# A change to a kernel

A Trainium2 kernel in Tile for eight cores. Each change is traced through the code before it is run; then its result is given, and at the end why.

## The inputs

From the reference program:

~~~python
D_MODEL = 1024
BATCH = 1
SEQ = 256
DEPTH = 4
N_MIXERS = 3
EPS = 1e-6
D_FF = 2816
MLSTM_HEADS = 4
MLSTM_DH = D_MODEL // MLSTM_HEADS
MLSTM_CHUNK = 64
CONV_WIDTH = 4
MLSTM_F_BIAS = 3.0
FOX_HEADS = 8
FOX_DH = D_MODEL // FOX_HEADS
Q_BLOCK = 128
FOX_F_BIAS = 2.0
GLA_HEADS = 4
GLA_DK_TOTAL = D_MODEL // 2
GLA_DK = GLA_DK_TOTAL // GLA_HEADS
GLA_DV = D_MODEL // GLA_HEADS
GLA_RANK = 16
GLA_TAU = 16.0
GLA_CHUNK = 64
N_A = (DEPTH + 2) // 3
N_B = (DEPTH + 1) // 3
N_C = DEPTH // 3
kernel_name = "hybrid_mlstm_fox_gla_macaron"
_drawn_inputs = setup_float32
def setup_float32(seed: int = 0) -> dict:
    key = jax.random.key(0)
    ks = jax.random.split(key, 24)
    D, F = D_MODEL, D_FF
    nrm = lambda k, shape, fan_in: jax.random.normal(k, shape, jnp.float32) * fan_in ** -0.5
    gain = lambda k, shape: 1.0 + 0.02 * jax.random.normal(k, shape, jnp.float32)
    small = lambda k, shape: 0.01 * jax.random.normal(k, shape, jnp.float32)
    mlstm_b = jnp.concatenate([small(ks[6], (N_A, MLSTM_HEADS)),
                               MLSTM_F_BIAS + 0.1 * jax.random.normal(ks[7], (N_A, MLSTM_HEADS), jnp.float32)], axis=-1)
    return {
        "x": jax.random.normal(ks[0], (BATCH, SEQ, D), jnp.float32),
        "norm_w": gain(ks[1], (DEPTH, 3, D)),
        "ffn_w_in": nrm(ks[2], (DEPTH, 2, D, 2 * F), D),
        "ffn_w_out": nrm(ks[3], (DEPTH, 2, F, D), F),
        "mlstm_w_in": nrm(ks[4], (N_A, D, 4 * D + 2 * MLSTM_HEADS), D),
        "mlstm_b_gate": mlstm_b,
        "mlstm_conv_w": nrm(ks[8], (N_A, CONV_WIDTH, 2 * D), CONV_WIDTH),
        "mlstm_norm_w": gain(ks[9], (N_A, D)),
        "mlstm_w_out": nrm(ks[10], (N_A, D, D), D),
        "fox_w_in": nrm(ks[11], (N_B, D, 4 * D + FOX_HEADS), D),
        "fox_b_f": FOX_F_BIAS + 0.1 * jax.random.normal(ks[12], (N_B, FOX_HEADS), jnp.float32),
        "fox_qk_norm": gain(ks[13], (N_B, 2, FOX_DH)),
        "fox_w_out": nrm(ks[14], (N_B, D, D), D),
        "gla_w_in": nrm(ks[15], (N_C, D, 2 * GLA_DK_TOTAL + 2 * D + GLA_RANK), D),
        "gla_w_gate_up": nrm(ks[16], (N_C, GLA_RANK, GLA_DK_TOTAL), GLA_RANK),
        "gla_b_gate": small(ks[17], (N_C, GLA_DK_TOTAL)),
        "gla_norm_w": gain(ks[18], (N_C, D)),
        "gla_w_out": nrm(ks[19], (N_C, D, D), D),
        "final_norm_w": gain(ks[20], (D,)),
    }
def setup_float32(seed=0):
    import zlib
    import numpy as np
    out = dict(_drawn_inputs(seed))
    spreads = {}
    factors = {'mlstm_norm_w': 3.292,
     'fox_b_f': 43.216,
     'fox_qk_norm': 8.0,
     'gla_b_gate': 8.0,
     'gla_norm_w': 20.52,
     'final_norm_w': 8.782}
    for name, (base, spread) in spreads.items():
        noise = np.random.default_rng([zlib.crc32(name.encode()), seed]).standard_normal(out[name].shape)
        drawn = base * np.exp(spread * noise) if base else spread * noise
        out[name] = __import__('jax').numpy.asarray(drawn.astype(out[name].dtype))
    for name, factor in factors.items():
        out[name] = (out[name] * factor).astype(out[name].dtype)
    return out
def setup_inputs():
    return {k: jnp.asarray(v).astype(jnp.bfloat16) for k, v in setup_float32(0).items()}
~~~

## The kernel

This version passes the check below. Parts that the changes do not touch are left out, as marked.

~~~python
from collections import deque
import concourse.bass as bass
from concourse import mybir
AX = ("core_a", "core_b", "hbm")
BF = mybir.dt.bfloat16
F32 = mybir.dt.float32
H16 = mybir.dt.float16
I32 = mybir.dt.int32
U8 = mybir.dt.uint8
ALU = mybir.AluOpType
ACTF = mybir.ActivationFunctionType
P = 128
NK = 8
D = 1024
FS = 352
GROUPS = [list(range(8))]
EPS = 1e-6
NEG = -1.0e30
FEED = 2
LAG = 1.0
LAT = 0.13
XCHG = 2.4
WINDOW = 0.2
PE = "pe"
LN_C = (0.98745544, -0.40841666, 0.11464399)
def input_shard_spec():
    return {
        "ffn_w_out": (None, None, AX, None),
        "mlstm_w_out": (None, AX, None),
        "fox_w_out": (None, AX, None),
        "gla_w_out": (None, AX, None),
        "mlstm_norm_w": (None, AX),
        "gla_norm_w": (None, AX),
    }
class Fiber:
    def __init__(self, gen, s, clock):
        self.gen, self.s, self.clock, self.end = gen, s, clock, clock
        self.done, self.on, self.pe = False, None, False
class Engine:
    def __init__(self, kern, eng, kind):
        self.kern, self.eng, self.kind = kern, eng, kind
    def __getattr__(self, name):
        fn = getattr(self.eng, name)
        def call(*args, **kw):
            out = args[0] if args else kw.get("out")
            n = 1
            for d in (kw["rhs"] if "rhs" in kw else out).shape[1:]:
                n *= d
            if self.kind == "pe":
                t = 0.00053 * max(n, 40)
                if "lhsT" in kw and kw["lhsT"].dtype == F32:
                    t *= 4
            elif self.kind == "dve":
                t = 0.075 + 0.00104 * n
            else:
                t = 0.13 + 0.0009 * n
            self.kern.spend(self.kind, t)
            return fn(*args, **kw)
        return call
class Kern:
    def __init__(self, tc, ins, out):
        self.tc, self.nc, self.ins, self.out = tc, tc.nc, ins, out
        self.s = 0
        self.trig = None
        self.pending = deque()
        self.cursub = [0, 0]
        self.fibers, self.chores, self.cur = [], deque(), Fiber(None, 0, 0.0)
        self.phase = [0.0, 0.1]
        self.free = {"pe": 0.0, "dve": 0.0, "act": 0.0}
        nc = tc.nc
        self.v, self.a, self.pe = Engine(self, nc.vector, "dve"), Engine(self, nc.scalar, "act"), Engine(self, nc.tensor, "pe")
    def spend(self, kind, t):
        at = max(self.cur.clock, self.free[kind])
        self.free[kind] = at + t
        self.cur.end = max(self.cur.end, at + t)
    def spawn(self, gen):
        f = Fiber(gen, self.s, self.cur.clock)
        self.fibers.append(f)
        return f
    def drive(self):
        while self.fibers:
            ready = [(max(f.clock, self.free["pe"]) if f.pe else f.clock, f) for f in self.fibers if f.on is None]
            now = min(t for t, f in ready) + WINDOW
            f = min((f for t, f in ready if t <= now), key=lambda f: self.phase[f.s])
            while self.chores and self.chores[0][0] <= f.clock:
                t, fn = self.chores.popleft()
                self.cur = Fiber(None, 0, f.clock)
                fn()
            self.cur, self.s = f, f.s
            r = next(f.gen, None)
            f.pe = False
            if r is None:
                f.done = True
                f.clock = max(f.clock, f.end + LAT)
                self.fibers.remove(f)
                for w in self.fibers:
                    if w.on is f:
                        w.on, w.clock = None, max(w.clock, f.clock)
            elif isinstance(r, Fiber):
                if r.done:
                    f.clock = max(f.clock, r.clock)
                else:
                    f.on = r
            elif r == PE:
                f.clock, f.pe = max(f.clock, f.end), True
            else:
                f.clock = max(f.clock, f.end + r)
        while self.chores:
            self.chores.popleft()[1]()
    def chore(self, delay, fn):
        self.chores.append((self.cur.clock + delay, fn))
    def dep(self, a, b, sync=False):
        kind = mybir.DependencyClass.Sync if sync else mybir.DependencyClass.NoSync
        self.tc.add_manual_dep(
            a, b.name, mybir.DependencyInfo(kind, mybir.DependencyReason.DATA), reason="order"
        )
    def ps(self, tag, shape=(P, 512), dt=F32):
        return self.pools[self.s, tag].tile(list(shape), dt, tag=f"{tag}{self.s}", name=f"{tag}{self.s}")
    def sm(self, n=1, dt=F32, tag="sm"):
        return self.small.tile([P, n], dt, tag=f"{tag}{n}_{self.s}", name=f"{tag}{n}_{self.s}")
    def wt(self, shape, dt, tag):
        return self.wk.tile(list(shape), dt, tag=f"{tag}{self.s}", name=f"{tag}{self.s}")
    def rsqrt16(self, x, n=1):
        v = self.v
        y = self.sm(n, I32, "rsy")
        v.tensor_scalar(y[:], x[:].bitcast(I32), -0.5, float(0x5F3759DF), op0=ALU.mult, op1=ALU.add)
        yield LAT
        cur = y[:].bitcast(F32)
        for it, c in ((0, 3.0), (1, 12.0)):
            t = self.sm(n, F32, f"rst{it}")
            if n == 1:
                v.scalar_tensor_tensor(t[:], cur, cur, x[:], op0=ALU.mult, op1=ALU.mult)
                yield LAT
            else:
                v.tensor_tensor(t[:], cur, cur, op=ALU.mult)
                yield LAT
                v.tensor_tensor(t[:], t[:], x[:], op=ALU.mult)
                yield LAT
            yn = self.sm(n, F32, f"rsv{it}")
            v.scalar_tensor_tensor(yn[:], t[:], c, cur, op0=ALU.subtract, op1=ALU.mult)
            yield LAT
            cur = yn[:]
        return yn
    def transpose_to(self, src_list, dt=H16, tag="misc"):
        nc = self.nc
        pt = self.ps(tag, (P, 1024), dt)
        ident = self.id_h if dt == H16 else self.id_b
        for i, s in enumerate(src_list):
            w = s.shape[1]
            self.pe.transpose(pt[:w, i * P:(i + 1) * P], s, ident[:])
        return pt
    def wload(self, out, in_):
        ins = self.nc.sync.dma_start(out=out, in_=in_)
        if self.gate is not None:
            self.dep(ins.ins, self.gate, sync=True)
            self.gate = None
        return ins
    def feed(self, n, sub=None, after=None):
        self.gate = after
        while self.pending:
            if sub is not None:
                if self.pending[0][0] > sub:
                    break
            elif n <= 0 or self.pending[0][0] > min(self.cursub) + 3:
                break
            n -= 1
            self.pending.popleft()[1]()
        self.gate = None
    def exchange(self, src, dst, last, ready_after, **pat):
        with self.tc.collective(replica_groups=GROUPS, shared_outs=[dst[:]], sems=1, stream=f"s{self.s}") as cc:
            if ready_after is not None:
                self.dep(cc.barrier_signals[0], ready_after)
            (recv,) = cc.sems
            inc = cc.remote_dma_broadcast_einops(dst[:], src[:], remote_sem=recv, **pat)
            t = cc.last_trigger.ins
            if self.trig is not None:
                self.dep(t, self.trig)
            self.trig = t
            cc.wait_inc(recv, inc, acquire=[dst[:]])
        self.feed(FEED, after=last.ins)
    def gather(self, src, dst, last, ready_after=None):
        self.exchange(src, dst, last, ready_after, repeat="R p f -> S p R f")
    def alltoall(self, src, dst, last, ready_after=None):
        self.exchange(src, dst, last, ready_after, rearrange="R p S f -> S p R f")
    def constants(self):
        nc, c = self.nc, self.const
        self.pid = nc.sync.partition_id()
        self.pid_a = nc.scalar.partition_id()
        self.own_v = nc.vector.partition_id() % 2
        self.ones_f = c.tile([P, P], F32, name="ones_f")
        nc.gpsimd.memset(self.ones_f[:], 1.0)
        self.zeros_f = c.tile([P, P], F32, name="zeros_f")
        nc.gpsimd.memset(self.zeros_f[:], 0.0)
        self.id_f = c.tile([P, P], F32, name="id_f")
        nc.gpsimd.affine_select(self.id_f[:], self.ones_f[:], [[-1, P]], ALU.is_equal, 0.0, base=0, channel_multiplier=1)
        self.ones_h = c.tile([P, P], H16, name="ones_h")
        nc.gpsimd.memset(self.ones_h[:], 1.0)
        self.id_h = c.tile([P, P], H16, name="id_h")
        nc.gpsimd.tensor_copy(self.id_h[:], self.id_f[:])
        self.id_b = c.tile([P, P], BF, name="id_b")
        nc.gpsimd.tensor_copy(self.id_b[:], self.id_f[:])
        self.up_f = c.tile([P, P], F32, name="up_f")
        nc.gpsimd.affine_select(self.up_f[:], self.ones_f[:], [[1, P]], ALU.is_ge, 0.0, base=0, channel_multiplier=-1)
        self.up_m1 = c.tile([P, P], F32, name="up_m1")
        nc.gpsimd.tensor_scalar(self.up_m1[:], self.up_f[:], -1.0, None, op0=ALU.add)
        self.mask_st = c.tile([P, P], F32, name="mask_st")
        nc.gpsimd.affine_select(self.mask_st[:], self.zeros_f[:], [[1, P]], ALU.is_ge, NEG, base=0, channel_multiplier=-1)
        self.mask_ts = c.tile([P, 2 * P], F32, name="mask_ts")
        nc.gpsimd.memset(self.mask_ts[:, 0:P], 0.0)
        nc.gpsimd.affine_select(self.mask_ts[:, P:], self.zeros_f[:], [[-1, P]], ALU.is_ge, NEG, base=0, channel_multiplier=1)
        self.up_u8 = c.tile([P, P], U8, name="up_u8")
        nc.gpsimd.tensor_copy(self.up_u8[:], self.up_f[:])
        ins = self.ins
        rows = c.tile([96, P], BF, name="nrows")
        nc.scalar.dma_start(out=rows[:], in_=ins["norm_w"].rearrange("l i (k p) -> (l i k) p", p=P))
        self.nw = c.tile([P, 12, NK], F32, name="nw")
        self.s = 0
        pt = self.ps("misc", (P, 1024), BF)
        self.pe.transpose(pt[:, 0:96], rows[:], self.id_b[0:96, 0:96])
        nc.vector.tensor_copy(self.nw[:].rearrange("p a k -> p (a k)"), pt[:, 0:96])
        self.pending.append((10, self.load_final))
    def load_final(self):
        self.fw = self.const.tile([P, D], BF, name="fw")
        self.wload(self.fw[:], self.ins["final_norm_w"][:].unsqueeze(0).broadcast_to([P, D]))
    def start_load(self):
        nc, x = self.nc, self.ins["x"]
        self.res, self.G = [None, None], [None, None]
        self.xr = [self.wk.tile([P, D], BF, tag=f"tq{s}", name=f"xr{s}") for s in range(2)]
        self.xo = self.const.tile([P, 2, P], BF, name="xo")
        nc.sync.dma_start(out=self.xr[0][:], in_=x[0, 0:P, :])
        for _ in range(2):
            self.pending.popleft()[1]()
        nc.sync.dma_start(out=self.xr[1][:], in_=x[0, P:2 * P, :])
        self.feed(0, sub=0)
        nc.sync.dma_start(
            out=self.xo[:], in_=x[0, :, bass.ds(self.pid * P, P)].rearrange("(s p) c -> p s c", p=P)
        )
        for _ in range(8):
            self.pending.popleft()[1]()
    def start(self, s):
        nc = self.nc
        g = self.gp.tile([P, NK, P], H16, tag=f"G{s}", name=f"G{s}")
        pt = self.transpose_to([self.xr[s][:, k * P:(k + 1) * P] for k in range(NK)], BF)
        self.v.tensor_copy(g[:].rearrange("p k r -> p (k r)"), pt[:])
        self.G[s] = g
        yield LAT
    def own_columns(self, s):
        pt = self.transpose_to([self.xo[:, s, :]], BF)
        r = self.resp.tile([P, P], F32, tag=f"res{s}", name=f"res{s}")
        self.a.copy(r[:], pt[:, 0:P])
        self.res[s] = r
    def scaled(self, s, sub):
        nc = self.nc
        G = self.G[s]
        Gw = self.wt([P, NK, P], H16, "Gw")
        for k in range(0, NK, 2):
            self.v.tensor_scalar(Gw[:, k, :], G[:, k, :], self.nw[:, sub, k:k + 1], None, op0=ALU.mult)
            self.a.activation(Gw[:, k + 1, :], G[:, k + 1, :], ACTF.Copy, scale=self.nw[:, sub, k + 1:k + 2])
        pg = self.ps("misc")
        for k in range(NK):
            self.pe.matmul(pg[:, 0:P], lhsT=G[:, k, :], rhs=G[:, k, :], start=k == 0, stop=k == NK - 1)
        return Gw, pg
    def half_r(self, pg, R):
        junk = self.f128.tile([P, P], F32, tag="f128", name="junk")
        ss = self.sm(1, F32, "ssx")
        self.v.scalar_tensor_tensor(
            junk[:], pg[:, 0:P], float(D) * EPS, self.id_f[:], op0=ALU.add, op1=ALU.mult, accum_out=ss[:]
        )
        R["ss"] = ss
        yield LAT
        R["rh"] = yield from self.rsqrt16(ss)
        R["r"] = self.full_r(R["rh"])
    def full_r(self, rh):
        r = self.sm(1, F32, "r")
        self.v.tensor_scalar(r[:], rh[:], 2.0, None, op0=ALU.mult)
        return r
    def project_out(self, s, yT, wout):
# ... lines 278 to 281 left out
        for hf in range(2):
# ... lines 283 to 286 left out
            if hf == 0:
                self.v.tensor_copy(flat[:, 0:512], po[:])
            else:
                last = self.a.copy(flat[:, 512:1024], po[:])
        if self.res[s] is None:
            self.own_columns(s)
        yield LAT
        rc = self.gp.tile([P, NK, P], H16, tag=f"R{s}", name=f"R{s}")
# ... lines 295 to 310 left out
        g = self.gp.tile([P, NK, P], H16, tag=f"G{s}", name=f"G{s}")
        self.gather(pay, g, last, self.mark[s])
        if self.cursub[s] != 11:
            new = self.resp.tile([P, P], F32, tag=f"res{s}", name=f"res{s}")
# ... lines 315 to 319 left out
    def finish_last(self, s):
        nc = self.nc
        flat = self.G[s][:].rearrange("p k c -> p (k c)")
        junk = self.wt([P, D], H16, "Gw")
        ss = self.sm(1, F32, "ss")
        self.a.activation(junk[:], flat, ACTF.Square, accum_out=ss[:])
        ms = self.sm(1, F32, "ms")
        self.v.tensor_scalar(ms[:], ss[:], 0.25, 0.25 * D * EPS, op0=ALU.mult, op1=ALU.add)
        r = yield from self.rsqrt16(ms)
        o = self.wt([P, D], BF, "part")
        self.v.scalar_tensor_tensor(o[:], flat, r[:], self.fw[:], op0=ALU.mult, op1=ALU.mult)
        nc.sync.dma_start(out=self.out[0, s * P:(s + 1) * P, :], in_=o[:])
        yield LAT
    def load_ffn(self, sub):
        l, i = sub // 3, (sub % 3) // 2
        w_in, w_out = self.ins["ffn_w_in"], self.ins["ffn_w_out"]
        W = {"in": [], "out": []}
        def load_in(k):
            t = self.wp.tile([P, 2, 2, FS], BF, tag=f"wi{k}", name=f"wi{k}")
            src = w_in[l, i, 2 * k * P:(2 * k + 2) * P, :].rearrange("(k p) (g f) -> p k g f", p=P, g=2)
            for kk in range(2):
                self.wload(t[:, kk, :, :], src[:, kk, :, bass.ds(self.pid * FS, FS)])
                W["in"].append(t[:, kk, :, :])
        def load_out(k, kk):
            t = self.wp.tile([P, D], BF, tag=f"wo{k}", name=f"wo{k}")
            self.wload(t[:kk, :], w_out[l, i, k * P:k * P + kk, :])
            W["out"].append(t[:kk, :])
        for k in range(NK // 2):
            self.pending.append((sub, lambda k=k: load_in(k)))
        for k, kk in ((0, P), (1, P), (2, FS - 2 * P)):
            self.pending.append((sub, lambda k=k, kk=kk: load_out(k, kk)))
        return W
    def ffn(self, s, sub, W):
        nc = self.nc
        Gw, pgram = self.scaled(s, sub)
        R = {}
        yield LAT
        rf = self.spawn(self.half_r(pgram, R))
        pg, pu = self.ps("gu"), self.ps("gu")
        def proj(g, pp):
            for k in range(NK):
                if sub == 0 and g == 0:
                    self.cur.clock = max(self.cur.clock, 2.0 + 0.55 * k)
                self.pe.matmul(pp[:, 0:FS], lhsT=Gw[:, k, :], rhs=W["in"][k][:, g, :], start=k == 0, stop=k == NK - 1)
                if k % 2:
                    yield LAT
        yield from proj(0, pg)
        h = self.wt([P, FS], H16, "fh")
        m = self.wt([P, FS], F32, "fm")
        def gate():
            yield rf
            rh = R["rh"]
            r4 = self.sm(1, F32, "r4")
            self.v.tensor_tensor(r4[:], rh[:], rh[:], op=ALU.mult)
            t = self.wt([P, FS], F32, "ft")
            self.a.activation(t[:], pg[:, 0:FS], ACTF.Tanh, scale=rh[:])
            yield LAT
            self.v.scalar_tensor_tensor(m[:], t[:], 1.0, pg[:, 0:FS], op0=ALU.add, op1=ALU.mult)
            R["r4"] = r4
            yield LAT
        gf = self.spawn(gate())
        yield from proj(1, pu)
        yield gf
        self.v.scalar_tensor_tensor(h[:], m[:], R["r4"][:], pu[:, 0:FS], op0=ALU.mult, op1=ALU.mult)
        yield LAT
        cuts = ((0, P), (P, P), (2 * P, FS - 2 * P))
        pt = self.transpose_to([h[:, a:a + w] for a, w in cuts])
        yield LAT
        hT = self.wt([P, 3, P], H16, "hT")
        self.v.tensor_copy(hT[:, 0:2, :].rearrange("p k r -> p (k r)"), pt[:, 0:2 * P])
        self.a.copy(hT[0:96, 2, :], pt[0:96, 2 * P:3 * P])
        yield LAT
        yield from self.project_out(s, [hT[:w, i, :] for i, (a, w) in enumerate(cuts)], W["out"])
    def log_sig_neg(self, x, bias=None, n=1):
        v, a = self.v, self.a
        new = (lambda tag: self.sm(1, F32, tag)) if n == 1 else (
            lambda tag: self.f128.tile([P, n], F32, tag="f128", name=tag))
        ab, e, mn = new("lsa"), new("lse"), new("lsm")
        if bias is None:
            v.scalar_tensor_tensor(ab[:], x, -1.0, x, op0=ALU.mult, op1=ALU.max)
            v.tensor_scalar(mn[:], x, 0.0, None, op0=ALU.min)
            yield LAT
        else:
            a.activation(ab[:], x, ACTF.Abs, bias=bias[:])
            v.tensor_scalar(mn[:], x, bias[:], 0.0, op0=ALU.add, op1=ALU.min)
        a.activation(e[:], ab[:], ACTF.Exp, scale=-1.0)
        yield LAT
        t0, t1, y = new("lst"), new("lsu"), new("lsy")
        v.tensor_scalar(t0[:], e[:], LN_C[2], LN_C[1], op0=ALU.mult, op1=ALU.add)
        yield LAT
# ... lines 410 to 419 left out
        if n == 1:
            out = self.small.tile([P, 1], F32, tag=f"nlf{self.s}", name=f"nlf{self.s}")
        else:
            out = new("lso")
        v.tensor_tensor(out[:], p[:], q[:], op=ALU.add)
        yield LAT
        return out
    def row_bc(self, r):
        nc = self.nc
        dg = self.b128.tile([P, P], H16, tag="b128", name="rdg")
        self.v.tensor_scalar(dg[:], self.id_h[:], r[:], None, op0=ALU.mult)
        yield LAT
        pb = self.ps("misc")
        self.pe.matmul(pb[:, 0:P], lhsT=self.ones_h[:], rhs=dg[:], start=True, stop=True)
        yield LAT
        rb = self.f128.tile([P, P], F32, tag="f128", name="rbc")
        self.a.copy(rb[:], pb[:, 0:P])
        yield LAT
        return rb
    def mixer_out(self, s, y, W):
        nc = self.nc
        pt = self.transpose_to([y[:]])
        yield LAT
        yT = self.wt([P, P], H16, "yT")
        if "on" in W:
            self.v.tensor_scalar(yT[:], pt[:, 0:P], W["on"][:], None, op0=ALU.mult)
        else:
            self.v.tensor_copy(yT[:], pt[:, 0:P])
        yield LAT
        yield from self.project_out(s, [yT[:]], [W["out"][:]])
    def load_wout(self, W, name, wsrc, nsrc=None):
        W["out"] = self.mw.tile([P, D], BF, name=name)
        self.wload(W["out"][:], wsrc)
        if nsrc is not None:
            nb = self.mw.tile([P, 1], BF, name=name + "n")
            self.nc.sync.dma_start(out=nb[:], in_=nsrc.unsqueeze(1))
            W["on"] = self.mw.tile([P, 1], F32, name=name + "nf")
            self.chore(8.0, lambda: self.v.tensor_copy(W["on"][:], nb[:]))
    def conv_taps(self):
        nc = self.nc
        h2 = (self.pid_a // 2) * 256
        cr = self.const.tile([4, 2, 2, 256], BF, name="mlcr")
        self.cd = [self.const.tile([P, 16, P], BF, name=f"mlcd{j}") for j in range(2)]
        cwf = self.const.tile([P, 32], F32, name="mlcwf")
        for j in range(2):
            nc.scalar.dma_start(
                out=cr[:, j, :, :],
                in_=self.ins["mlstm_conv_w"][j].rearrange("t (g c) -> t g c", g=2)[:, :, bass.ds(h2, 256)],
            )
        def taps():
            pt = self.ps("misc", (P, 1024), BF)
            for j in range(2):
                for m in range(4):
                    nc.tensor.transpose(
                        pt[:, j * 16 + m * 4:j * 16 + m * 4 + 4],
                        cr[:, j, m // 2, (m % 2) * P:(m % 2 + 1) * P], self.id_b[0:4, 0:4],
                    )
            self.v.tensor_copy(cwf[:], pt[:, 0:32])
        def diag(j, i):
            self.v.tensor_scalar(self.cd[j][:, i, :], self.id_h[:], cwf[:, j * 16 + i:j * 16 + i + 1], None, op0=ALU.mult)
        self.chore(1.0, taps)
        for j in range(2):
            for i in range(16):
                self.chore(1.2 + 0.3 * i + 5.0 * j, lambda j=j, i=i: diag(j, i))
    def load_mlstm(self, sub):
        nc, ins, pid = self.nc, self.ins, self.pid
        j = sub // 9
        wi = ins["mlstm_w_in"]
        h2 = (pid // 2) * 256
        W = {"qkv": [], "st": [], "cd": self.cd[j]}
        src = wi[j].rearrange("(k p) n -> p k n", p=P)
        def smalls():
            gt = self.mw.tile([P, NK, 2], BF, name="mlg")
            for t in range(2):
                nc.sync.dma_start(out=gt[:, :, t:t + 1], in_=src[:, :, bass.ds(4096 + 4 * t + pid // 2, 1)])
            W["g"] = gt
            bg = self.mw.tile([P, 2], BF, name="mlb")
            for t in range(2):
                nc.sync.dma_start(
                    out=bg[:, t:t + 1],
                    in_=ins["mlstm_b_gate"][j:j + 1, bass.ds(4 * t + pid // 2, 1)].broadcast_to([P, 1]),
                )
            W["b"] = self.mw.tile([P, 2], F32, name="mlbf")
            self.chore(8.0, lambda: self.v.tensor_copy(W["b"][:], bg[:]))
            W["QK"] = self.mw.tile([P, 4, 3 + 256], H16, name="mlQK")
            W["va"] = [self.mw.tile([P, 257], H16, name=f"mlva{s}") for s in range(2)]
            def prep():
                self.v.memset(W["QK"][:, :, 0:3], 0.0)
                for s in range(2):
                    self.v.memset(W["va"][s][:, 256:257], 1.0)
            self.chore(8.0, prep)
        def load_k(k):
            t = self.mw.tile([P, 768], BF, name=f"mlqkv{k}")
            qk = wi[j, k * P:(k + 1) * P, 0:3072].rearrange("p (g f) -> p g f", g=3)
            self.wload(t[:].rearrange("p (g f) -> p g f", g=3), qk[:, :, bass.ds(h2, 256)])
            W["qkv"].append(t)
        def load_o():
            t = self.mw.tile([P, NK, P], BF, name="mlo")
            self.wload(t[:], src[:, :, bass.ds(3072 + pid * P, P)])
            W["o"] = t
        self.pending.append((sub, smalls))
        for k in range(NK):
            self.pending.append((sub, lambda k=k: load_k(k)))
        self.pending.append((sub, load_o))
        self.pending.append((sub, lambda: self.load_wout(W, "mlwo", ins["mlstm_w_out"][j], ins["mlstm_norm_w"][j])))
        return W
    def mlstm(self, s, sub, W):
        nc = self.nc
        v, a, pe = self.v, self.a, self.pe
        Gw, pgram = self.scaled(s, sub)
        pgt = self.ps("misc")
        for k in range(NK):
            pe.matmul(pgt[:, 0:2], lhsT=Gw[:, k, :], rhs=W["g"][:, k, :], start=k == 0, stop=k == NK - 1)
        prev = W["st"][0] if s else None
        R, S = {}, {}
        W["st"].append(S)
        yield LAT
        rf = self.spawn(self.half_r(pgram, R))
        def rows():
            yield rf
            R["rb"] = yield from self.row_bc(R["r"])
        bf = self.spawn(rows())
        def gates():
# ... lines 543 to 546 left out
            gi = gt[:, 0:1]
            nlf = yield from self.log_sig_neg(gt[:, 1:2])
            rg = self.f128.tile([P, P], F32, tag="f128", name="rg")
            v.tensor_scalar(rg[:], self.up_f[:], nlf[:], None, op0=ALU.mult)
            yield LAT
            rg2 = self.f128.tile([P, P], F32, tag="f128", name="rg2")
            v.scalar_tensor_tensor(rg2[:], self.id_f[:], gi, rg[:], op0=ALU.mult, op1=ALU.add)
            pa = self.ps("misc")
            pe.matmul(pa[:, P:P + 1], lhsT=self.up_f[:], rhs=nlf[:], start=True, stop=True)
            if not s:
                pe.matmul(pa[:, P + 1:P + 2], lhsT=self.ones_f[:], rhs=nlf[:], start=True, stop=True)
            yield LAT
# ... lines 559 to 565 left out
            M = self.wt([P, P], F32, "M")
            v.tensor_tensor_scan(M[:], self.zeros_f[:], pa[:, 0:P], prev["Mp"][:] if s else 0.0, op0=ALU.add, op1=ALU.max)
            if not s:
                S["ap"] = self.small.tile([P, 1], F32, tag="mlap", name="mlap")
                v.tensor_tensor(S["ap"][:], acol[:], nb[:, 1:2], op=ALU.subtract)
                S["Mp"] = self.small.tile([P, 1], F32, tag="mlMp", name="mlMp")
            yield LAT
            T = self.f128.tile([P, P], F32, tag="f128", name="T")
            v.tensor_tensor(T[:], self.mask_st[:], M[:], op=ALU.subtract)
            if not s:
                v.tensor_tensor(S["Mp"][:], M[:, P - 1:P], nb[:, 1:2], op=ALU.subtract)
            R["blocks"] = []
            if s:
                Dp = self.f128.tile([P, P], F32, tag="f128", name="Dp")
# ... lines 580 to 582 left out
            Dt = self.f128.tile([P, P], F32, tag="f128", name="Dt")
            a.activation(Dt[:], T[:], ACTF.Exp, bias=acol[:])
            R["blocks"].append((S, Dt))
            junk = self.f128.tile([P, P], F32, tag="f128", name="junk")
# ... lines 587 to 593 left out
        for m in range(4):
            for k in range(NK):
                pe.matmul(pqk[:, m * P:(m + 1) * P], lhsT=W["qkv"][k][:, m * P:(m + 1) * P], rhs=Gw[:, k, :], start=k == 0, stop=k == NK - 1)
                if k % 4 == 3:
                    yield PE
        def values():
            prow = self.ps("gu")
            for k in range(NK):
                pe.matmul(prow[:, 0:256], lhsT=Gw[:, k, :], rhs=W["qkv"][k][:, 512:768], start=k == 0, stop=k == NK - 1)
                if k % 4 == 3:
                    yield PE
            va = S["va"] = W["va"][s]
            a.activation(va[:, 0:256], prow[:, 0:256], ACTF.Copy, scale=R["r"][:])
            for k in range(NK):
                pe.matmul(prow[:, 256:384], lhsT=Gw[:, k, :], rhs=W["o"][:, k, :], start=k == 0, stop=k == NK - 1)
            yield LAT
            to = self.f128.tile([P, P], F32, tag="f128", name="to")
            a.activation(to[:], prow[:, 256:384], ACTF.Tanh, scale=R["rh"][:])
            yield LAT
            t1 = R["t1"] = self.f128.tile([P, P], F32, tag="f128", name="t1")
# ... lines 614 to 639 left out
        psc = self.ps("misc")
        for i, st in enumerate(([prev] if s else []) + [S]):
            for m in range(2):
                pe.matmul(psc[:, i * P:(i + 1) * P], lhsT=st["qk"][:, 2 + m, :], rhs=qk[:, m, :], start=m == 0, stop=m == 1)
# ... lines 644 to 646 left out
        for i, (st, dd) in enumerate(R["blocks"]):
            pt = self.b128.tile([P, P], H16, tag="b128", name="Pt")
# ... lines 649 to 663 left out
        dm = self.sm(1, F32, "dm")
        v.tensor_scalar(dm[:], den[:], R["emt"][:], 1.0e17, op0=ALU.max, op1=ALU.min)
        yield LAT
        d2 = self.sm(1, F32, "d2")
# ... lines 668 to 671 left out
        yield LAT
        cc = yield from self.rsqrt16(ms)
        y = self.wt([P, P], H16, "y")
        v.scalar_tensor_tensor(y[:], R["t1"][:], cc[:], pn[:, bass.ds(self.own_v * P, P)], op0=ALU.mult, op1=ALU.mult)
        yield LAT
        yield from self.mixer_out(s, y, W)
    def load_fox(self, sub):
        nc, ins, pid = self.nc, self.ins, self.pid
        wi = ins["fox_w_in"][0]
        W = {"w": [], "st": []}
        def smalls():
            ft = self.mw.tile([P, NK, 1], BF, name="fxg")
            nc.sync.dma_start(out=ft[:], in_=wi.rearrange("(k p) n -> p k n", p=P)[:, :, bass.ds(4096 + pid, 1)])
            W["g"] = ft
            bb = self.mw.tile([P, 1], BF, name="fxb")
            nc.sync.dma_start(out=bb[:], in_=ins["fox_b_f"][0:1, bass.ds(pid, 1)].broadcast_to([P, 1]))
            W["b"] = self.mw.tile([P, 1], F32, name="fxbf")
            qn = self.mw.tile([P, 2], BF, name="fxqn")
            nc.sync.dma_start(out=qn[:], in_=ins["fox_qk_norm"][0].rearrange("t p -> p t"))
            W["qn"] = self.mw.tile([P, 2], F32, name="fxqnf")
            W["kT"] = self.mw.tile([P, 2 * P], H16, name="fxkT")
            def prep():
                self.v.tensor_copy(W["b"][:], bb[:])
                self.v.tensor_scalar(W["qn"][:, 0:1], qn[:, 0:1], 0.5 * float(P) ** -0.5, None, op0=ALU.mult)
                self.v.tensor_scalar(W["qn"][:, 1:2], qn[:, 1:2], 0.5, None, op0=ALU.mult)
            self.chore(8.0, prep)
        def load_k(k):
            t = self.mw.tile([P, 512], BF, name=f"fx{k}")
            src = wi[k * P:(k + 1) * P, 0:4096].rearrange("p (g f) -> p g f", g=4)
            self.wload(t[:].rearrange("p (g f) -> p g f", g=4), src[:, :, bass.ds(pid * P, P)])
            W["w"].append(t)
        self.pending.append((sub, smalls))
        for k in range(NK):
            self.pending.append((sub, lambda k=k: load_k(k)))
        self.pending.append((sub, lambda: self.load_wout(W, "fxo", ins["fox_w_out"][0])))
        return W
    def fox(self, s, sub, W):
        nc = self.nc
        v, a, pe = self.v, self.a, self.pe
        Gw, pgram = self.scaled(s, sub)
        pgt = self.ps("misc")
        for k in range(NK):
            pe.matmul(pgt[:, 0:1], lhsT=Gw[:, k, :], rhs=W["g"][:, k, :], start=k == 0, stop=k == NK - 1)
        yield LAT
        R, S = {}, {}
        W["st"].append(S)
        rf = self.spawn(self.half_r(pgram, R))
        def gates():
            yield rf
            gf = self.sm(1, F32, "gf")
            v.scalar_tensor_tensor(gf[:], pgt[:, 0:1], R["r"][:], W["b"][:], op0=ALU.mult, op1=ALU.add)
            yield LAT
            nlf = yield from self.log_sig_neg(gf[:])
            lhn = S["lhn"] = self.wt([P, P], F32, "lhn")
            v.tensor_scalar(lhn[:], self.ones_f[:], nlf[:], None, op0=ALU.mult)
            yield LAT
        gf = self.spawn(gates())
        pa = self.ps("gu")
        for k in range(NK):
            pe.matmul(pa[:, 0:256], lhsT=Gw[:, k, :], rhs=W["w"][k][:, 0:256], start=k == 0, stop=k == NK - 1)
            if k % 4 == 3:
                yield PE
        def values():
            pb = self.ps("gu")
            for k in range(NK):
                pe.matmul(pb[:, 0:256], lhsT=Gw[:, k, :], rhs=W["w"][k][:, 256:512], start=k == 0, stop=k == NK - 1)
                if k % 4 == 3:
                    yield PE
            yield rf
            va = S["va"] = self.wt([P, P], H16, "fv")
            a.activation(va[:], pb[:, 0:P], ACTF.Copy, scale=R["r"][:])
            yield LAT
            to = R["to"] = self.f128.tile([P, P], F32, tag="f128", name="to")
# ... lines 745 to 756 left out
        yield LAT
        rq = yield from self.rsqrt16(ms, 2)
        qkn = self.wt([P, 2, P], H16, "qkn")
        v.tensor_scalar(qkn[:, 0, :], pa[:, 0:P], rq[:, 0:1], None, op0=ALU.mult)
# ... lines 761 to 764 left out
        qT = self.b128.tile([P, P], H16, tag="b128", name="fqT")
# ... lines 766 to 776 left out
        L = self.wt([P, 2 * P], F32, "L")
# ... lines 778 to 790 left out
        PT = self.wt([P, 2 * P], H16, "PT")
# ... lines 792 to 799 left out
        tg = self.f128.tile([P, P], F32, tag="f128", name="t1")
        v.tensor_scalar(tg[:], R["to"][:], 1.0, cr[:], op0=ALU.add, op1=ALU.mult)
# ... lines 802 to 804 left out
        yield LAT
        yield from self.mixer_out(s, y, W)
    def load_gla(self, sub):
        nc, ins, pid = self.nc, self.ins, self.pid
# ... lines 809 to 811 left out
        W = {"qk": [], "st": [], "AT": []}
        def smalls():
            gl = self.mw.tile([P, NK, 16], BF, name="glg")
            nc.sync.dma_start(out=gl[:], in_=wr[:, :, 3072:3088])
            W["glr"] = gl
            W["up"] = self.mw.tile([16, P], BF, name="glup")
            nc.sync.dma_start(out=W["up"][:], in_=ins["gla_w_gate_up"][0][:, bass.ds(hd, P)])
            bb = self.mw.tile([P, 1], BF, name="glb")
            nc.sync.dma_start(out=bb[:], in_=ins["gla_b_gate"][0:1, bass.ds(hd, P)].rearrange("a p -> p a"))
            W["b"] = self.mw.tile([P, 1], F32, name="glbf")
            W["AT"] = [self.mw.tile([P, P], H16, name=f"glAT{s}") for s in range(2)]
            def prep():
                self.v.tensor_copy(W["b"][:], bb[:])
                for s in range(2):
                    self.v.memset(W["AT"][s][:], 0.0)
            self.chore(8.0, prep)
        def load_k(k):
            rows = wi[k * P:(k + 1) * P, :]
            t = self.mw.tile([P, 256], BF, name=f"gl{k}")
            self.wload(t[:].rearrange("p (g f) -> p g f", g=2), rows[:, 0:1024].rearrange("p (g f) -> p g f", g=2)[:, :, bass.ds(hd, P)])
            W["qk"].append(t)
        def load_v(k):
            if not k:
                W["v"] = self.mw.tile([P, NK, 256], BF, name="glv")
            self.wload(W["v"][:, 4 * k:4 * k + 4, :], wr[:, 4 * k:4 * k + 4, bass.ds(1024 + (pid // 2) * 256, 256)])
        def load_r():
            W["r"] = self.mw.tile([P, NK, P], BF, name="glr")
            self.wload(W["r"][:], wr[:, :, bass.ds(2048 + pid * P, P)])
        self.pending.append((sub, smalls))
        for k in range(NK):
            self.pending.append((sub, lambda k=k: load_k(k)))
        for k in range(2):
            self.pending.append((sub, lambda k=k: load_v(k)))
        self.pending.append((sub, load_r))
        self.pending.append((sub, lambda: self.load_wout(W, "glo", ins["gla_w_out"][0], ins["gla_norm_w"][0])))
        return W
    def gla(self, s, sub, W):
        nc = self.nc
        v, a, pe = self.v, self.a, self.pe
        H = 64
        Gw, pgram = self.scaled(s, sub)
        R, S = {}, {}
        W["st"].append(S)
        prev = W["st"][0] if s else None
        yield LAT
        rf = self.spawn(self.half_r(pgram, R))
        def rows():
            yield rf
            R["rb"] = yield from self.row_bc(R["r"])
        bf = self.spawn(rows())
        pq = self.ps("gu")
        for k in range(NK):
            pe.matmul(pq[0:16, 256:384], lhsT=W["glr"][:, k, :], rhs=Gw[:, k, :], start=k == 0, stop=k == NK - 1)
        yield LAT
        def gates():
            gl = self.wk.tile([16, P], H16, tag=f"glr{s}", name=f"glr{s}")
# ... lines 868 to 873 left out
            xs = self.f128.tile([P, P], F32, tag="f128", name="gxs")
            v.tensor_tensor(xs[:], pl[:, 0:P], R["rb"][:], op=ALU.mult)
            yield LAT
            nl = yield from self.log_sig_neg(xs[:], W["b"], P)
            g = S["g"] = self.wt([P, P], F32, "gg")
            v.tensor_tensor_scan(g[:], nl[:], self.zeros_f[:], prev["g"][:, P - 1:P] if s else 0.0, op0=ALU.add, op1=ALU.add)
            yield LAT
            df = self.f128.tile([P, P], F32, tag="f128", name="gdf")
# ... lines 882 to 897 left out
            if s:
# ... lines 899 to 902 left out
                R["eqo"] = self.f128.tile([P, P], F32, tag="f128", name="geqo")
                a.activation(R["eqo"][:], g[:], ACTF.Exp, scale=-1.0 / 16, bias=e0[:, 0:1])
                R["eko"] = self.f128.tile([P, P], F32, tag="f128", name="geko")
# ... lines 906 to 908 left out
        for m in range(2):
            for k in range(NK):
                pe.matmul(pq[:, m * P:(m + 1) * P], lhsT=W["qk"][k][:, m * P:(m + 1) * P], rhs=Gw[:, k, :], start=k == 0, stop=k == NK - 1)
                if k % 4 == 3:
                    yield PE
        def values():
            pv = self.ps("gu")
            for k in range(NK):
                pe.matmul(pv[:, 0:256], lhsT=Gw[:, k, :], rhs=W["v"][:, k, :], start=k == 0, stop=k == NK - 1)
                if k % 4 == 3:
                    yield PE
            for k in range(NK):
                pe.matmul(pv[:, 256:384], lhsT=Gw[:, k, :], rhs=W["r"][:, k, :], start=k == 0, stop=k == NK - 1)
            yield rf
            va = S["va"] = self.wt([P, 256], H16, "gva")
            a.activation(va[:], pv[:, 0:256], ACTF.Copy, scale=R["r"][:])
            yield LAT
            to = self.f128.tile([P, P], F32, tag="f128", name="to")
            a.activation(to[:], pv[:, 256:384], ACTF.Tanh, scale=R["rh"][:])
            t2 = R["t2"] = self.f128.tile([P, P], F32, tag="f128", name="t2")
            yield LAT
            t1 = self.f128.tile([P, P], F32, tag="f128", name="t1")
# ... lines 931 to 936 left out
        qs = self.f128.tile([P, P], F32, tag="f128", name="gqs")
# ... lines 938 to 949 left out
        if s:
            qo = self.b128.tile([P, P], BF, tag="b128", name="gqo")
            v.tensor_tensor(qo[:], R["eqo"][:], qs[:], op=ALU.mult)
            ko = self.b128.tile([P, P], BF, tag="b128", name="gko")
# ... lines 954 to 960 left out
        if s:
            pO = self.ps("misc")
            pe.matmul(pO[:, 0:P], lhsT=ko[:], rhs=qo[:], start=True, stop=True)
            AO = self.b128.tile([P, P], H16, tag="b128", name="gAO")
# ... lines 965 to 967 left out
        AT = W["AT"][s]
# ... lines 969 to 983 left out
        yield LAT
        cc = yield from self.rsqrt16(ms)
        y = self.wt([P, P], H16, "y")
        v.scalar_tensor_tensor(y[:], R["t2"][:], cc[:], pn[:, bass.ds(self.own_v * P, P)], op0=ALU.mult, op1=ALU.mult)
        yield LAT
        yield from self.mixer_out(s, y, W)
    def stream(self, s):
        yield from self.start(s)
        for sub in range(12):
            self.cursub[s], self.phase[s] = sub, self.cur.clock
            self.feed(0, sub=sub)
            yield from self.fns[sub](s, sub, self.Ws[sub])
        yield from self.finish_last(s)
    def run(self):
        tc = self.tc
# ... lines 999 to 1012 left out
        ):
# ... lines 1014 to 1021 left out
            for sub in range(12):
                kind = (sub // 3) % 3
                self.Ws.append(load[kind](sub) if sub % 3 == 1 else self.load_ffn(sub))
                self.fns.append(fn[kind] if sub % 3 == 1 else self.ffn)
            self.start_load()
            E = mybir.EngineType
            with tc.manual_schedule(engines={E.PE, E.DVE, E.Activation}):
                self.fibers = [Fiber(self.stream(0), 0, 0.0), Fiber(self.stream(1), 1, LAG)]
                self.drive()
def kernel(tc, ins, outs):
    Kern(tc, ins, outs[0]).run()
~~~

## The check

Each version is built for the chip and then run in the instruction-level simulator with its race detector on. The run must end, and the outputs must be finite and agree with the reference within bounds. A version can fail by a data race, a semaphore race, a deadlock, NaN or inf, wrong values, a read of memory that it has not written, or a refusal by the build. The simulator fills memory that was never written with NaN and refuses most reads of bytes that still belong to an earlier tile. Tile gives a tile its slot at its first write; tiles of one tag take their slots in the order in which the code first writes them, while other ready work may be reordered; a deadlock over slots is found when the kernel is built.

## Change 1, to the kernel above

~~~diff
--- before.py
+++ after.py
@@ -47,7 +47,7 @@
             for d in (kw["rhs"] if "rhs" in kw else out).shape[1:]:
                 n *= d
             if self.kind == "pe":
-                t = 0.00053 * max(n, 40)
+                t = 0.0006 * max(n, 40)
                 if "lhsT" in kw and kw["lhsT"].dtype == F32:
                     t *= 4
             elif self.kind == "dve":
@@ -109,6 +109,7 @@
             self.chores.popleft()[1]()
     def chore(self, delay, fn):
         self.chores.append((self.cur.clock + delay, fn))
+        self.chores = deque(sorted(self.chores, key=lambda c: c[0]))
     def dep(self, a, b, sync=False):
         kind = mybir.DependencyClass.Sync if sync else mybir.DependencyClass.NoSync
         self.tc.add_manual_dep(
@@ -167,6 +168,7 @@
             self.pending.popleft()[1]()
         self.gate = None
     def exchange(self, src, dst, last, ready_after, **pat):
+        print("VT", self.s, round(self.cur.end,2))
         with self.tc.collective(replica_groups=GROUPS, shared_outs=[dst[:]], sems=1, stream=f"s{self.s}") as cc:
             if ready_after is not None:
                 self.dep(cc.barrier_signals[0], ready_after)
@@ -227,15 +229,13 @@
         self.res, self.G = [None, None], [None, None]
         self.xr = [self.wk.tile([P, D], BF, tag=f"tq{s}", name=f"xr{s}") for s in range(2)]
         self.xo = self.const.tile([P, 2, P], BF, name="xo")
-        nc.sync.dma_start(out=self.xr[0][:], in_=x[0, 0:P, :])
-        for _ in range(2):
-            self.pending.popleft()[1]()
-        nc.sync.dma_start(out=self.xr[1][:], in_=x[0, P:2 * P, :])
+        for s in range(2):
+            nc.sync.dma_start(out=self.xr[s][:], in_=x[0, s * P:(s + 1) * P, :])
         self.feed(0, sub=0)
         nc.sync.dma_start(
             out=self.xo[:], in_=x[0, :, bass.ds(self.pid * P, P)].rearrange("(s p) c -> p s c", p=P)
         )
-        for _ in range(8):
+        for _ in range(7):
             self.pending.popleft()[1]()
     def start(self, s):
         nc = self.nc
@@ -356,14 +356,18 @@
         yield LAT
         rf = self.spawn(self.half_r(pgram, R))
         pg, pu = self.ps("gu"), self.ps("gu")
+        def proj_first():
+            for k in range(NK):
+                self.cur.clock = max(self.cur.clock, 2.0 + 0.55 * k + 2.5 * s)
+                for g, pp in ((0, pg), (1, pu)):
+                    self.pe.matmul(pp[:, 0:FS], lhsT=Gw[:, k, :], rhs=W["in"][k][:, g, :], start=k == 0, stop=k == NK - 1)
+                yield PE
         def proj(g, pp):
             for k in range(NK):
-                if sub == 0 and g == 0:
-                    self.cur.clock = max(self.cur.clock, 2.0 + 0.55 * k)
                 self.pe.matmul(pp[:, 0:FS], lhsT=Gw[:, k, :], rhs=W["in"][k][:, g, :], start=k == 0, stop=k == NK - 1)
                 if k % 2:
                     yield LAT
-        yield from proj(0, pg)
+        yield from proj(0, pg) if sub else proj_first()
         h = self.wt([P, FS], H16, "fh")
         m = self.wt([P, FS], F32, "fm")
         def gate():
@@ -378,7 +382,8 @@
             R["r4"] = r4
             yield LAT
         gf = self.spawn(gate())
-        yield from proj(1, pu)
+        if sub:
+            yield from proj(1, pu)
         yield gf
         self.v.scalar_tensor_tensor(h[:], m[:], R["r4"][:], pu[:, 0:FS], op0=ALU.mult, op1=ALU.mult)
         yield LAT
@@ -477,10 +482,10 @@
             self.v.tensor_copy(cwf[:], pt[:, 0:32])
         def diag(j, i):
             self.v.tensor_scalar(self.cd[j][:, i, :], self.id_h[:], cwf[:, j * 16 + i:j * 16 + i + 1], None, op0=ALU.mult)
-        self.chore(1.0, taps)
+        self.chore(0.8, taps)
         for j in range(2):
             for i in range(16):
-                self.chore(1.2 + 0.3 * i + 5.0 * j, lambda j=j, i=i: diag(j, i))
+                self.chore(0.9 + 0.01 * i if not j else 40.0 + 0.9 * i, lambda j=j, i=i: diag(j, i))
     def load_mlstm(self, sub):
         nc, ins, pid = self.nc, self.ins, self.pid
         j = sub // 9
~~~

### Trace

1. The hunks in order.
 - `Engine`: the modelled PE cost rises from 0.00053 to 0.0006 per column; this affects only the order in which fibers and chores are emitted.
 - `chore`: the deque is re-sorted by time after each append.
 - `exchange`: a `print` at build time.
 - `start_load`: the two pops between the x loads go, and the later 8 pops become 7. This touches `pending`, the sync queue and the wi, wo and ml tiles.
 - `ffn`: `proj_first` interleaves pg and pu (two "gu" tiles) when sub is 0. Its clock floor gains 2.5*s, and `proj(1, pu)` is skipped for sub 0.
 - `conv_taps`: taps at 0.8; diag at 0.9 + 0.01i for j=0 and at 40 + 0.9i for j=1. This touches `cwf` and `cd[0]`, `cd[1]`.

2. Cost constant. `spend` feeds only `free` and `end`, which select the next fiber in `drive`. Data dependencies stay with Tile. The risk is a new interleaving of the shared tags "f128" and "b128", which both streams draw from. Their `bufs` sit in the left-out part of run, so no count can be formed.

3. Sorted chores. `drive` rereads `self.chores` on every test, so rebinding the deque is safe. The key is `c[0]` alone, so lambdas are never compared, and equal times keep their order. Does any chore need an earlier one with a later time? Taps at 0.8 writes `cwf` and the first diag at 0.9 reads it: right order. The load chores are independent of each other.

4. Diag, j=0. Stream 0 runs `start` at clock 0: the modelled copy of 1024 takes 1.14, so its clock becomes about 1.27. Stream 1 is at 1.0, and the window reaches 1.2, so stream 1 comes next. Before it, chores up to 1.0 are emitted: taps and most diags of j=0. The rest (up to 1.05) follow at the next pick. `cd[0]` is read in sub 1, far later. Taps takes a misc0 tile; the only earlier stream-0 holder, the transpose of `start`, already has its copy emitted. The PE then waits for the `cr` DMA, issued earlier from the scalar queue, which waits on nothing from the PE.

5. Diag, j=1. The last is at 40 + 13.5 = 53.5. `load_mlstm` gives `cd[1]` to `sub // 9` = 1, which is sub 10. Seven FFN subs precede it (0, 2, 3, 5, 6, 8, 9), each with about 3.4 of projection, 1.8 of output and two exchanges of 2.4, so each takes over 10. Three mixers come on top. Sub 10 starts well past 53.5, so all sixteen writes are emitted before the first read.

6. What do the pops in `start_load` now take? `load_mlstm` reads `self.pid` and `self.cd[j]` at once, so `constants` and `conv_taps` ran before the loop that fills `pending`. Unless an unseen line reorders it, the front entry is `(10, load_final)`. Before, two pops took load_final and load_in(0), the feed took six, and 8 pops took smalls and k0 to k6. Now `self.feed(0, sub=0)` meets 10 > 0 and breaks at once. The 7 pops take load_final, load_in 0 to 3 and load_out 0 and 1.

7. Is load_out(2) lost? `stream(0)` calls `self.feed(0, sub=sub)` with sub 0 before the ffn; it pops `(0, load_out 2)` and stops at sub 1. `W["out"]` has three entries before `project_out`, and `W["in"]` has all eight slices before `proj_first`. Nothing is missing.

8. The sub-1 smalls now wait for stream 0's first exchange, which feeds two items: smalls and k0. Their chores sit at c + 8.0, where c is that exchange's clock. Does a reader of `W["b"]`, `W["QK"]` or `W["va"]` get emitted first? If so, a tile without a writer would be read.
 - After the alltoall, a wait of 2.4 counted from `end` = c - 0.13 gives c + 2.27, supposing the left-out lines yield XCHG there.
 - The reduction of eight 128-column blocks and the residual add are left out; about 1.1 if done on the PE plus one vector op.
 - Another exchange, again counted from `end`, gives sub 1 a start near c + 5.6 to c + 5.9.
 - `scaled`: ACT 4 * 0.245 = 0.98, plus 0.13. `half_r`: 0.34 + 5 * 0.21 + 0.21, about 1.6. The bias read behind `yield rf` thus falls near c + 8.3 to c + 8.6.
 The chore at c + 8.0 is popped just before it, by a narrow margin of some tenths; contention from stream 1 only delays the reader. The deciding lines are left out, so this is likely and not certain. The QK pad and the ones column of va are read after 32 projection matmuls of 0.077 and are later still.

9. `W["on"]` for sub 1. Exchanges pop two items each; by the start of sub 1 about six of its eleven are out, and `feed(0, sub=1)` pops the rest, load_wout among them. Its chore is 8.0 after that start. `mixer_out` comes after rsqrt, the gate chain (log_sig_neg, scan, Exp), scores, the denominator, a second rsqrt and a transpose, beyond 10. The order holds. For subs 4, 7 and 10 the smalls are popped a sub or more ahead, and load_wout at worst at the mixer's start, for subs 7 and 10 with the same margin (sub 4 has no `W["on"]`).

10. `proj_first`. Trips: k=0 writes pg then pu with start; k=4 accumulates both; k=7 stops both. The operands are `Gw[:, k, :]` and `W["in"][k][:, g, :]`, 352 columns, inside one bank of 512 fp32. Two open accumulation groups harm each other only in one bank and quadrant, since the first matmul clears bits over a whole 2 KiB bank (the Trainium skill, PSUM). Separate [P, 512] fp32 tiles occupy separate banks, so neither clears the other.

11. Can "gu" hold two tiles per stream? With one slot, pu's first write would wait for pg's release, which comes after the loop: a deadlock. The `bufs` value is left out. The passing gla keeps pq live until it is scaled while `values` fills pv of the same tag, and the old ffn starts pu while `gate` still reads pg. That structure points to at least two slots; the size is not printed.

12. Control flow. `yield from proj(0, pg) if sub else proj_first()` parses as a choice of generator. Afterwards `gate` is spawned, pu is complete, and `yield gf` holds h until `R["r4"]` and m exist. No read loses its writer. `yield PE` sets the clock to at least `end`, and 2.5*s only shifts stream 1.

13. `print` uses `self.cur.end`, which every Fiber has. Exchange order still follows the emitted chain `self.trig`, the same on every core.

14. Weighing. No certain fault emerges. The riskiest new access is the gate bias `W["b"]`, whose copy is now timed 8.0 after the first exchange; `yield rf` after two exchanges and `scaled` closes it narrowly. If it slipped, a read of unwritten memory would come first. Next comes a slot deadlock in "gu" or "f128" under the new order. The forecast is that the version passes.

Verdict before the run: it passes the check (chance of passing: 73 in 100).

### Result

The version passed the check.

## Why change 1 passed

A near version read memory that it had not written, or went out of bounds:

~~~text
concourse.bass_interp.WorkerFailure: Worker process crashed during simulation: 1 (exit code 1), 2 (exit code 1), 3 (exit code 1), 4 (exit code 1), 5 (exit code 1), 6 (exit code 1), 8 (exit code 1)
Worker 1 raised RuntimeError: Attempt to read data for sbuf tensor mlbf_398 (id: 64) accessed memory that's uninitialized
(The other workers' errors are in this exception's `raised`, and on stderr.)
~~~

From that version to this one:

~~~diff
--- before.py
+++ after.py
@@ -110,4 +110,5 @@
     def chore(self, delay, fn):
         self.chores.append((self.cur.clock + delay, fn))
+        self.chores = deque(sorted(self.chores, key=lambda c: c[0]))
     def dep(self, a, b, sync=False):
         kind = mybir.DependencyClass.Sync if sync else mybir.DependencyClass.NoSync
~~~

The weakest point is the deferred copy `self.v.tensor_copy(W["b"][:], bg[:])`, queued by `self.chore(8.0, ...)` in `smalls`. `drive` looks only at the head: `while self.chores and self.chores[0][0] <= f.clock`. Change 1 puts the second taps set at `40.0 + 0.9 * i`, up to 53.5, in the deque before `smalls` runs. Appended in arrival order, the bias copy would wait behind an entry due at 40.0. The added `sorted(self.chores, key=lambda c: c[0])` brings it to the front when its own time comes.

The near version differs from this one only by that line, and its message names `mlbf_398`, the tile of `W["b"]`, as uninitialized. The reader is likely in `gates`, whose deciding lines are left out. The last clock floor of stream 0 is 2.0 + 0.55 * 7 = 5.85. By step 5's figures about 1.8 of output and two exchanges of 2.4 follow it in sub 0, with the gate and the transposes between, so mixer sub 1 comes far before 40.

The rule is the code's: in a first-in queue tested only at its head, a late entry holds back every entry behind it that is due earlier. The kernel before the change had no sort either. There the last diag was due at 1.2 + 4.5 + 5.0 = 10.7 and `smalls` was popped in `start_load`, so the copy was held back only to about 10.7.

On a chip. No chip run of this version is shown, and a pass in the simulator leaves that open.

The trace in hindsight. The forecast was right, but the trace missed what carries the pass. Step 8 picked the right tile and step 14 ranked it first. Step 14 is false, as the whole reason, in "`yield rf` after two exchanges and `scaled` closes it narrowly": the near version has those lines and still read `mlbf` unwritten; they close it only together with the sort in `chore`. Step 3 tested the sort only for safety and missed that entries due at 40.0 to 53.5 would block the 8.0 chores. Step 4 is false in "the only earlier stream-0 holder": `constants` also takes a misc0 tile, but its copy into `self.nw` is emitted there, so nothing turns on it. The recounts hold: 7 pops in step 6, 53.5 in step 5, about 1.6 for `half_r` in step 8.

Step 8's exchange timing and step 11's slot count rested on left-out lines. The pass settles, for the simulator, the bias margin and the doubts over "gu" and "f128" slots.

To carry over. When a change gives deferred work in a queue tested only at its head a much later due time, check whether later-queued work with earlier due times is blocked behind it past its first reader, and which line keeps the queue in time order.
